# A change to a kernel

A Trainium2 kernel in Tile. Each change is traced through the code before it is run; then its result is given, and at the end why.

## The inputs

From the reference program:

~~~python
D_MODEL = 1024
BATCH = 1
SEQ = 1024
DEPTH = 2
N_MIXERS = 2
N_A = (DEPTH + N_MIXERS - 1) // N_MIXERS
N_B = DEPTH // N_MIXERS
RWKV_HEAD = 64
RWKV_HEADS = D_MODEL // RWKV_HEAD
D_DECAY_LORA = max(32, int(round(1.8 * D_MODEL ** 0.5 / 32)) * 32)
D_AAA_LORA = max(32, int(round(1.8 * D_MODEL ** 0.5 / 32)) * 32)
D_MV_LORA = max(32, int(round(1.3 * D_MODEL ** 0.5 / 32)) * 32)
D_GATE_LORA = max(32, int(round(0.6 * D_MODEL ** 0.8 / 32)) * 32)
GN_EPS = RWKV_HEAD * 1e-5
ATT_HEADS = 16
ATT_HEAD_DIM = D_MODEL // ATT_HEADS
KV_LATENT = 128
IDX_HEADS = 8
IDX_DIM = 64
TOPK_MAX = 256
TOPK_DIV = 4
Q_BLOCK = 128
DSA_PROJ = ATT_HEADS * ATT_HEAD_DIM + KV_LATENT + IDX_HEADS * IDX_DIM + IDX_DIM + IDX_HEADS
REL_BUCKETS = 32
REL_MAX_DIST = 128
FFN_HIDDEN = -(-8 * D_MODEL // (3 * 256)) * 256
DEEPNORM_ALPHA = (2 * DEPTH) ** 0.25
DEEPNORM_BETA = (8 * DEPTH) ** -0.25
LN_EPS = 1e-5
kernel_name = 'hybrid_rwkv7_dsa_deepnorm_adaln'
~~~

The reference program's inputs, by name, type and shape:

~~~text
x: float32 [1, 1024, 1024]
c: float32 [1, 1024]
ada_w: float32 [2, 1024, 6144]
ada_b: float32 [2, 6144]
ln_g: float32 [2, 2, 1024]
ln_b: float32 [2, 2, 1024]
ffn_w_in: float32 [2, 1024, 5632]
ffn_w_out: float32 [2, 2816, 1024]
rwkv_mu: float32 [1, 6, 1024]
rwkv_w_rkv: float32 [1, 3, 1024, 1024]
rwkv_w0: float32 [1, 1024]
rwkv_w1: float32 [1, 1024, 64]
rwkv_w2: float32 [1, 64, 1024]
rwkv_a0: float32 [1, 1024]
rwkv_a1: float32 [1, 1024, 64]
rwkv_a2: float32 [1, 64, 1024]
rwkv_v0: float32 [0, 1024]
rwkv_v1: float32 [0, 1024, 32]
rwkv_v2: float32 [0, 32, 1024]
rwkv_g1: float32 [1, 1024, 160]
rwkv_g2: float32 [1, 160, 1024]
rwkv_k_k: float32 [1, 1024]
rwkv_k_a: float32 [1, 1024]
rwkv_r_k: float32 [1, 16, 64]
rwkv_lnx_g: float32 [1, 1024]
rwkv_lnx_b: float32 [1, 1024]
rwkv_w_out: float32 [1, 1024, 1024]
dsa_w_in: float32 [1, 1024, 1736]
dsa_kv_norm: float32 [1, 128]
dsa_w_uk: float32 [1, 16, 64, 128]
dsa_w_uv: float32 [1, 16, 128, 64]
dsa_w_out: float32 [1, 1024, 1024]
rel_bias: float32 [32, 16]
~~~

## The kernel

This version passes the check below. Parts that the changes do not touch are left out, as marked.

~~~python
import math
from contextlib import ExitStack
import numpy as np
import concourse.bass as bass
import concourse.tile as tile
from concourse import mybir
from concourse._compat import with_exitstack
F32 = mybir.dt.float32
F32R = mybir.dt.float32r
BF16 = mybir.dt.bfloat16
I32 = mybir.dt.int32
I16 = mybir.dt.int16
AF = mybir.ActivationFunctionType
OP = mybir.AluOpType
AX = mybir.AxisListType
PSUM = bass.MemoryType.PSUM
P = 128
T = 1024
D = 1024
KT = D // P
HN = 512
NTT = HN // P
FH = 2816
FT = FH // P
LAG = 2
KAPPA = math.exp(-0.5)
ALPHA = 4.0 ** 0.25
LN_EPS = 1e-5
GN_EPS = 64e-5
RMS_EPS = 1e-6
NEG = -1.0e30
LOWEST = -3.0e38
TOPK = 256
C_ID, C_CEN, C_M, C_M64, C_RST, C_CS, C_CN, C_BLK, C_E4 = 0, 128, 256, 512, 576, 640, 768, 896, 1024
C_ALL = 1025
# ... lines 36 to 62 left out
def dap(ap, off, dims):
    return bass.AP(tensor=ap.tensor, offset=ap.offset + off, ap=[list(d) for d in dims])
@with_exitstack
def trunk(ctx, tc, a, out):
    nc = tc.nc
    S = ctx.enter_context
    def pool(st, name, bufs=1, space=None, side=None):
        kw = {} if space is None else {"space": space}
        if side:
            kw["side"] = side
        return st.enter_context(tc.tile_pool(name=name, bufs=bufs, reuse_waits="tile", **kw))
# ... lines 74 to 76 left out
    def banks(st, name, **bufs):
        cur.append((pool(st, name, space=PSUM), bufs))
        st.callback(cur.pop)
    def psx(tag):
        p, bufs = cur[-1]
        return p.tile([P, 512], F32, tag=tag, bufs=bufs[tag], name="ps" + tag)
# ... lines 83 to 85 left out
    V = nc.vector
    A = nc.scalar
    G = nc.gpsimd
    dma = nc.sync.dma_start
    def act(o, i, f=AF.Identity, **kw):
        return A.activation(o, i, f, **kw)
    lastv = [None]
    def sub(eng, lo, x, hi):
        i = eng.tensor_tensor(lo, x, hi.bitcast(F32), op=OP.subtract)
        if eng is V:
            lastv[0] = i
    def hilo(hi, lo, x, eng=G):
        V.tensor_scalar(hi, x, 1.0, None, op0=OP.mult)
        sub(eng, lo, x, hi)
    def gmul(o, x, y):
        G.tensor_tensor(o, x, y, op=OP.mult)
    cst = cp.tile([P, C_ALL], F32, name="cst")
# ... lines 103 to 106 left out
    vf = cp.tile([P, NV1 + NV2 + 48], F32, name="vf")
    modf = cp.tile([P, 2, 48], F32, name="modf")
    sa = ExitStack()
    banks(sa, "psA", t=2, u=1, g=2, l=3)
    with ExitStack() as st:
        p0 = pool(st, "p0")
        r1 = p0.tile([P, P], F32, name="r1")
        r2 = p0.tile([P, P], F32, name="r2")
        r3 = p0.tile([P, P], F32, name="r3")
# ... lines 116 to 128 left out
        c8 = p0.tile([8, P], F32, name="c8")
        dma(c8, dap(a["c"], 0, [[P, 8], [1, P]]))
        s8 = p0.tile([8, P], F32, name="s8")
        act(s8, c8, AF.Silu)
        pt = pst()
        nc.tensor.transpose(pt[:, 0:NV1], r1[:NV1, :], ident[:NV1, :NV1])
# ... lines 135 to 138 left out
        csr = cp.tile([P, 8, 32], F32, name="csr")
# ... lines 140 to 145 left out
    ommu = cp.tile([P, 48], F32, name="ommu")
    V.tensor_scalar(ommu, mu, -1.0, 1.0, op0=OP.mult, op1=OP.add)
    omka = cp.tile([P, 8], F32, name="omka")
    V.tensor_scalar(omka, kav, -1.0, 1.0, op0=OP.mult, op1=OP.add)
    ones = cp.tile([P, 1], F32, name="ones")
    V.memset(ones, 1.0)
    mhalf = cp.tile([P, 8], F32, name="mhalf")
    V.memset(mhalf, -0.5)
    gne = cp.tile([P, 1], F32, name="gne")
# ... lines 155 to 157 left out
    def wst():
        return wp.tile([P, 1024], F32, tag="wst", bufs=3, name="wst")
    def split(st, n=1024, step=512):
        hi, lo = [], []
        for c in range(0, n, step):
            m = min(step, n - c)
            h_ = wp.tile([P, 512], F32R, tag="whi", bufs=6, name="whi")
            l_ = wp.tile([P, 512], F32R, tag="wlo", bufs=6, name="wlo")
            A.copy(h_[:, :m], st[:, c:c + m])
            sub(low[0], l_[:, :m], st[:, c:c + m], h_[:, :m])
            low.append(low.pop(0))
            hi.append(h_)
            lo.append(l_)
        return hi, lo
    def wcols(w, off, ld, ncol=P):
        st = wst()
        dma(st[:, :KT * ncol].rearrange("p (k n) -> p k n", n=ncol), dap(w, off, [[ld, P], [P * ld, KT], [1, ncol]]))
        kp = 512 // ncol
        hi, lo = split(st, KT * ncol, kp * ncol)
        v = lambda t: [t[k // kp][:, k % kp * ncol:k % kp * ncol + ncol] for k in range(KT)]
        return v(hi), v(lo)
    def wrows(w, k0, nk, col, ld, perm=False):
        st = wst()
        st3 = st[:, :nk * 512].rearrange("p (k n) -> p k n", n=512)
        if perm:
            for b in range(2):
                dma(st3[64 * b:64 * b + 64], dap(w, (k0 + b) * P * ld + col, [[ld, 64], [64 * ld, 2], [1, 512]]))
        else:
            dma(st3, dap(w, k0 * P * ld + col, [[ld, P], [P * ld, nk], [1, 512]]))
        hi, lo = split(st, nk * 512)
        return hi, lo
    def mm3(o, lh, ll, rh, rl, first, last):
        mm(o, lh, rh, start=first, stop=False)
        mm(o, lh, rl, start=False, stop=False)
        mm(o, ll, rh, start=False, stop=last)
    bank = ["g"]
    def proj_fm(w, off, ld, xhi, xlo, ncol=P, c=slice(0, 512)):
        wh, wl = wcols(w, off, ld, ncol)
        o = psx(bank[0])
        for k in range(KT):
            mm3(o[:ncol, c], wh[k], wl[k], xhi[k][:, c], xlo[k][:, c], k == 0, k == KT - 1)
        return o
# ... lines 200 to 214 left out
            pm = tmp()
            A.copy(pm, o)
            mp = pst()
            for i in range(4):
                mm(mp[:, i:i + 1], pm[:, i * P:(i + 1) * P], e4, start=i == 0, stop=True, skip_group_check=True)
            V.tensor_tensor(modf[:, l, j * 4:j * 4 + 4], mp[:, 0:4], adb[l][:, j * 4:j * 4 + 4], op=OP.add)
            yield
    def take(gen, n=1000):
        for _ in range(n):
            if next(gen, gen) is gen:
                return
    es = [slice(0, 64), slice(64, 128)]
    def weave(ga, na, gb, nb):
        ia = ib = 0
        while ga or gb:
            if ga and (not gb or ia * nb <= ib * na):
                ia += 1
                ga = None if next(ga, ga) is ga else ga
            else:
                ib += 1
                gb = None if next(gb, gb) is gb else gb
    def ada_v(l, j, stage, tmp):
        acc = tmp()
        for k2 in range(4):
            st = stage()
            dma(st.rearrange("p (k n) -> p k n", n=512),
                dap(a["ada_w"], l * D * 6 * D + 2 * k2 * P * 6 * D + j * 512, [[6 * D, P], [P * 6 * D, 2], [1, 512]]))
            for i in range(2):
                k = 2 * k2 + i
                if k == 0:
                    V.tensor_scalar(acc, st[:, 0:512], csr[:, 0, 0:1], None, op0=OP.mult)
                else:
                    V.scalar_tensor_tensor(acc, st[:, i * 512:i * 512 + 512], csr[:, k, 0:1], acc, op0=OP.mult, op1=OP.add)
        mp = pst()
        for i in range(4):
            mm(mp[:, i:i + 1], acc[:, i * P:(i + 1) * P], ones, start=i == 0, stop=True, skip_group_check=True)
        V.tensor_tensor(modf[:, l, j * 4:j * 4 + 4], mp[:, 0:4], adb[l][:, j * 4:j * 4 + 4], op=OP.add)
    def ada_done(l, tmp):
        pt = pst()
        nc.tensor.transpose(pt[:48, :P], modf[:, l, :], ident)
        r = tmp()[:48, :P]
        V.tensor_copy(r, pt[:48, :P])
        dma(modd[l], r)
    hsc = cp.tile([P, 4, 8], F32, name="hsc")
    hbi = cp.tile([P, 4, 8], F32, name="hbi")
    def hin_vec(l, s):
        i = 2 * l + s
        sh = modf[:, l, 24 * s:24 * s + 8]
        sc = modf[:, l, 24 * s + 8:24 * s + 16]
        if i == 0:
            V.tensor_scalar(hsc[:, 0, :], sc, 1.0, None, op0=OP.add)
            V.tensor_copy(hbi[:, 0, :], sh)
        else:
            pl, p_s = (i - 1) // 2, (i - 1) % 2
            V.scalar_tensor_tensor(hsc[:, i, :], sc, 1.0, lng(pl, p_s), op0=OP.add, op1=OP.mult)
            V.scalar_tensor_tensor(hbi[:, i, :], sc, 1.0, lnb(pl, p_s), op0=OP.add, op1=OP.mult)
            V.tensor_tensor(hbi[:, i, :], hbi[:, i, :], sh, op=OP.add)
    BW = 384
    bsd = tc.dram_tile([16, P * (BW + 1)], F32, name="bsd")
    def bias_table():
        st = wst()
        rb_, oh_, gr = st[0:32, 0:16], st[0:32, 128:512], st[0:16, 512:896]
        dma(rb_, a["rel_bias"])
        dma(oh_, a["onehot"])
        o = pst()
        mm(o[:16, 0:BW], rb_, oh_, start=True, stop=True)
        V.tensor_copy(gr, o[:16, 0:BW])
        dma(bsd.rearrange("h (q i) -> h q i", i=BW + 1)[:, :, 0:BW], gr[:, None, :].to_broadcast([16, P, BW]))
    with ExitStack() as st:
        ta = pool(st, "ada0")
        take(ada(0, 0, 4, lambda: ta.tile([P, D], F32, tag="ast", bufs=12, name="ast"),
                 lambda: ta.tile([P, 512], F32, tag="pm", bufs=2, name="pm")))
    hin_vec(0, 0)
    zd = [[tc.dram_tile([HN, D], F32, name=f"z{i}_{h}") for h in range(2)] for i in range(3)]
    bkd = [tc.dram_tile([P, KT, 2, HN], F32, name=f"bkd{h}") for h in range(2)]
    vad = [tc.dram_tile([P, 3, KT, HN], F32, name=f"var{h}") for h in range(2)]
    nsd = [tc.dram_tile([KT, P, HN], F32, name=f"nsd{h}") for h in range(2)]
    tsd = [tc.dram_tile([128, 64, 64], F32, name=f"tsd{h}") for h in range(2)]
    t1d = [tc.dram_tile([128, 32, 32], F32, name=f"t1d{h}") for h in range(2)]
    sgd = [tc.dram_tile([160, HN], F32, name=f"sgd{h}") for h in range(2)]
    bod = [tc.dram_tile([P, KT, HN], F32, name=f"bod{h}") for h in range(2)]
    g2d = tc.dram_tile([160, D], F32, name="g2d")
    for e in range(2):
        for b in range(2):
            dma(dap(g2d, e * P + b * 64, [[D, 160], [256, 4], [1, 64]]), dap(a["rwkv_g2"], e * 64 + b * P, [[D, 160], [256, 4], [1, 64]]))
    f1 = cp.tile([P, KT, 16], F32, name="f1")
    f2 = cp.tile([P, KT, 16], F32, name="f2")
    hcar = cp.tile([P, KT], F32, name="hcar")
    def ptile(p1, tag="tmp", bufs=7):
        return p1.tile([P, HN], F32, tag=tag, bufs=bufs, name=tag)
    def mixer(hf, p1, h):
        def mix(m, ft):
            t = ptile(p1)
            act(t, h[ft][:, 1:513], scale=ommu[:, m * 8 + ft:m * 8 + ft + 1])
            V.scalar_tensor_tensor(t, h[ft][:, 0:512], mu[:, m * 8 + ft:m * 8 + ft + 1], t, op0=OP.mult, op1=OP.add)
            return t
        return mix
    def rwkv_head(hf, p1, res):
        h = [p1.tile([P, 513], F32, tag="h", bufs=8, name="h") for _ in range(KT)]
        for ft in range(KT):
            if hf == 0:
                V.memset(h[ft][:, 0:1], 0.0)
            else:
                V.tensor_copy(h[ft][:, 0:1], hcar[:, ft:ft + 1])
        for tt in range(NTT):
            xt = wst()
            dma(xt, a["x"][0, hf * HN + tt * P:hf * HN + tt * P + P, :])
            for q in range(2):
                pt = pst()
                for i in range(4):
                    ft = q * 4 + i
                    nc.tensor.transpose(pt[:, i * P:(i + 1) * P], xt[:, ft * P:(ft + 1) * P], ident)
                for i in range(4):
                    ft = q * 4 + i
                    ho, hi_ = h[ft][:, 1 + tt * P:1 + (tt + 1) * P], pt[:, i * P:(i + 1) * P]
                    if q == 0:
                        act(ho, hi_, scale=hsc[:, 0, ft:ft + 1], bias=hbi[:, 0, ft:ft + 1])
                    else:
                        V.tensor_scalar(ho, hi_, hsc[:, 0, ft:ft + 1], hbi[:, 0, ft:ft + 1], op0=OP.mult, op1=OP.add)
            yield
        if hf == 0:
            for ft in range(KT):
                V.tensor_copy(hcar[:, ft:ft + 1], h[ft][:, 512:513])
        mix = mixer(hf, p1, h)
        lr = lambda: p1.tile([P, 1024], F32, tag="lr", bufs=2, name="lr")
        wa = lr().rearrange("p (k n) -> p k n", n=128)
        dma(wa[:, :, 0:64], dap(a["rwkv_w1"], 0, [[64, P], [64 * P, KT], [1, 64]]))
        dma(wa[:, :, 64:128], dap(a["rwkv_a1"], 0, [[64, P], [64 * P, KT], [1, 64]]))
        ga = lr().rearrange("p (k n) -> p k n", n=128)
        dma(ga, dap(a["rwkv_g1"], 0, [[160, P], [160 * P, KT], [1, 128]]))
        gb_ = p1.tile([P, KT, 32], F32, tag="lr2", name="lr2")
        dma(gb_, dap(a["rwkv_g1"], 128, [[160, P], [160 * P, KT], [1, 32]]))
        pa, pg, pg2 = psx("l"), psx("l"), psx("l")
        for ft in range(KT):
            f, l = ft == 0, ft == KT - 1
            xw, xa, xg = mix(3, ft), mix(4, ft), mix(5, ft)
            mm(pa[0:64, :], wa[:, ft, 0:64], xw, start=f, stop=l, skip_group_check=True)
            mm(pa[64:128, :], wa[:, ft, 64:128], xa, start=f, stop=l, skip_group_check=True)
            mm(pg, ga[:, ft, :], xg, start=f, stop=l)
            mm(pg2[:32, :], gb_[:, ft, :], xg, start=f, stop=l)
            if ft % 2 == 1:
                yield
        tw = ptile(p1, "tw", 1)
        act(tw[0:64, :], pa[0:64, :], AF.Tanh)
        A.copy(tw[64:128, :], pa[64:128, :])
        for src, r0, n in ((pg, 0, 128), (pg2, 128, 32)):
            t = ptile(p1)
            act(t[:n, :], src[:n, :], AF.Sigmoid)
            dma(sgd[hf][r0:r0 + n, :], t[:n, :])
        w2 = lr()
        dma(w2[0:64, :], a["rwkv_w2"][0])
        dma(w2[64:128, :], a["rwkv_a2"][0])
        res += [h, tw, w2]
        yield
    def rwkv_proj(hf, p1, head, between, betweenv):
        tmp = lambda tag="tmp", bufs=7: ptile(p1, tag, bufs)
        h, tw, w2 = head
        mix = mixer(hf, p1, h)
        def mix2(m):
            hi, lo = [], []
            for ft in range(KT):
                t = mix(m, ft)
                hi.append(p1.tile([P, HN], F32R, tag="xs", bufs=20, name="xs"))
                lo.append(p1.tile([P, HN], F32R, tag="xs", bufs=20, name="xs"))
                hilo(hi[ft], lo[ft], t, V if ft % 3 == 2 else G)
            return hi, lo
        dd, av = [], []
        rstb = cst[:, None, C_RST:C_RST + 64].to_broadcast([P, 8, 64])
        rst = tmp("rst", 1)
        V.tensor_copy(rst.rearrange("p (c t) -> p c t", t=64), rstb)
        def low_rank_out():
            for ft in range(KT):
                o = psg()
                mm(o, w2[0:64, ft * P:(ft + 1) * P], tw[0:64, :], start=True, stop=True)
                sg = tmp()
                act(sg, o, AF.Sigmoid, bias=w0[:, ft:ft + 1])
                o = psg()
                mm(o, w2[64:128, ft * P:(ft + 1) * P], tw[64:128, :], start=True, stop=True)
                av.append(p1.tile([P, HN], F32, tag="ak", bufs=16, name="av"))
                act(av[ft], o, AF.Sigmoid, bias=a0[:, ft:ft + 1])
                cs = tmp()
                V.tensor_tensor_scan(cs, rst, sg, 0.0, op0=OP.mult, op1=OP.add)
                c3 = cs.rearrange("p (c t) -> p c t", t=64)
                d = p1.tile([P, 8, 65], F32, tag="d", bufs=8, name="d")
                V.tensor_tensor(d[:, :, 1:65], c3, c3[:, :, 31:32].to_broadcast([P, 8, 64]), op=OP.subtract)
                V.tensor_scalar(d[:, :, 0], c3[:, :, 31], -1.0, None, op0=OP.mult)
                dd.append(d)
        def spill(arr, t):
            if arr in "bk":
                for e in range(2):
                    dma(bkd[hf][64 * e:64 * e + 64, spill.ft, "bk".index(arr) ^ e, :], t[64 * e:64 * e + 64, :])
            else:
                dma(vad[hf][:, "var".index(arr), spill.ft, :], t)
        v3 = lambda t: t.rearrange("p (c t) -> p c t", t=64)
        xh, xl = mix2(1)
        low_rank_out()
        kt, rn = [], []
        def k_rest(ft):
            spill.ft = ft
            kkn = rn[ft]
            act(kkn, kkn, AF.Ln)
            act(kkn, kkn, AF.Exp, scale=-0.5)
            em = p1.tile([P, 8, 65], F32, tag="em", bufs=2, name="em")
            act(em, dd[ft], AF.Exp, scale=KAPPA)
            act(dd[ft], dd[ft], AF.Exp, scale=-KAPPA)
            V.tensor_copy(f1[:, ft, hf * 8:hf * 8 + 8], dd[ft][:, :, 64])
            V.tensor_copy(f2[:, ft, hf * 8:hf * 8 + 8], em[:, :, 0])
            V.scalar_tensor_tensor(kkn, kt[ft], kkv[:, ft:ft + 1], kkn, op0=OP.mult, op1=OP.mult)
            at = tmp("sp", 4)
            V.scalar_tensor_tensor(v3(at), v3(kkn), -1.0, dd[ft][:, :, 0:64], op0=OP.mult, op1=OP.mult)
            spill("a", at)
            V.tensor_tensor(kkn, kkn, av[ft], op=OP.mult)
            bt = tmp("sp", 4)
            V.tensor_tensor(v3(bt), v3(kkn), em[:, :, 1:65], op=OP.mult)
            spill("b", bt)
            G.tensor_scalar(av[ft], av[ft], kav[:, ft:ft + 1], omka[:, ft:ft + 1], op0=OP.mult, op1=OP.add)
            gmul(kt[ft], kt[ft], av[ft])
            k2 = tmp("sp", 4)
            gmul(v3(k2), v3(kt[ft]), em[:, :, 1:65])
            spill("k", k2)
            en = tmp("en", 2)
            for e in range(2):
                r0 = 64 * e
                o = pst()
                for c in range(8):
                    mm(o[r0:r0 + 64, c * 64:c * 64 + 64], at[r0:r0 + 64, c * 64:c * 64 + 64],
                       bt[r0:r0 + 64, c * 64:c * 64 + 64], start=c == 0, stop=True, skip_group_check=True)
                V.tensor_tensor(v3(en)[r0:r0 + 64], v3(o)[r0:r0 + 64],
                                cst[r0:r0 + 64, None, C_M64:C_M64 + 64].to_broadcast([64, 8, 64]), op=OP.mult)
            dma(nsd[hf][ft], en)
        for ft in range(KT):
            o = proj_fm(a["rwkv_w_rkv"], D * D + ft * P, D, xh, xl)
            kt.append(p1.tile([P, HN], F32, tag="ak", bufs=16, name="kt"))
            A.copy(kt[ft], o)
            sq = tmp()
            act(sq, o, AF.Square, scale=kkv[:, ft:ft + 1])
            o = psu()
            mm(o, blk, sq, start=True, stop=True)
            rn.append(tmp())
            V.tensor_scalar(rn[ft], o, 1e-24, None, op0=OP.max)
            between(ft)
            if ft >= LAG:
                k_rest(ft - LAG)
        for ft in range(KT - LAG, KT):
            k_rest(ft)
        xh, xl = mix2(2)
        for ft in range(KT):
            o = proj_fm(a["rwkv_w_rkv"], 2 * D * D + ft * P, D, xh, xl)
            vt = tmp("sp", 4)
            A.copy(vt, o)
            spill.ft = ft
            spill("v", vt)
            betweenv(ft)
        xh, xl = mix2(0)
        for ft in range(KT):
            spill.ft = ft
            vt = tmp()
            dma(vt, vad[hf][:, 0, ft, :])
            o = proj_fm(a["rwkv_w_rkv"], ft * P, D, xh, xl)
            rt = tmp("sp", 4)
            V.tensor_tensor(v3(rt), v3(o), dd[ft][:, :, 1:65], op=OP.mult)
            spill("r", rt)
            rk = tmp()
            V.scalar_tensor_tensor(rk, o, rkv[:, ft:ft + 1], kt[ft], op0=OP.mult, op1=OP.mult)
            o = psu()
            mm(o, blk, rk, start=True, stop=True)
            V.tensor_tensor(vt, vt, o, op=OP.mult)
            for e in range(2):
                dma(bod[hf][64 * (ft % 2):64 * (ft % 2) + 64, ft // 2 * 2 + e, :], vt[64 * e:64 * e + 64, :])
            between(8 + ft)
        between(16)
    def tinv_dve(hf, tp):
        for b in range(2):
            n_ = tp.tile([P, 32, 32], F32, tag="tn", name="tn")
            x_ = tp.tile([P, 32, 32], F32, tag="tx", name="tx")
            for c in range(8):
                dma(n_[16 * c:16 * c + 16], dap(nsd[hf], b * (32 * HN + 32) + c * 64, [[64 * HN, 16], [HN, 32], [1, 32]]))
            V.memset(x_, 0.0)
            V.memset(x_.rearrange("p a b -> p (a b)")[:, 0:1024:33], 1.0)
            for s in range(31):
                m = 31 - s
                t_ = tp.tile([P, 256], F32, tag="tt", bufs=1, name="tt")
                tv = t_[:, :m * (s + 1)].rearrange("p (t j) -> p t j", j=s + 1)
                V.tensor_tensor(tv, n_[:, s + 1:32, s, None].to_broadcast([P, m, s + 1]),
                                x_[:, s, None, 0:s + 1].to_broadcast([P, m, s + 1]), op=OP.mult)
                V.tensor_tensor(x_[:, s + 1:32, 0:s + 1], x_[:, s + 1:32, 0:s + 1], tv, op=OP.add)
                yield
            if b == 0:
                dma(t1d[hf], x_)
            xt = tp.tile([P, 32, 32], F32, tag="tn", name="tn")
            V.tensor_copy(xt, x_.rearrange("p t j -> p j t"))
            dma(dap(tsd[hf], b * (32 * 64 + 32), [[4096, P], [64, 32], [1, 32]]), xt)
            yield
    def tinv_merge(hf, g, tp):
        n1, t1, t2 = (tp.tile([P, 8, 32], F32, tag=f"m{i}", name=f"m{i}") for i in range(3))
        qs = [slice(32 * q, 32 * q + 32) for q in range(4)]
        for q in range(4):
            uq = g * 32 + q * 8
            dma(n1[qs[q]], dap(nsd[hf], (uq % 16 * 64 + 32) * HN + uq // 16 * 64, [[HN, 32], [64 * HN, 8], [1, 32]]))
            dma(t1[qs[q]], dap(t1d[hf], uq * 1024, [[32, 32], [1024, 8], [1, 32]]))
            dma(t2[qs[q]], dap(tsd[hf], uq * 4096 + 32 * 64 + 32, [[64, 32], [4096, 8], [1, 32]]))
        for lh in (n1, t1):
            r_ = tp.tile([P, 8, 32], F32, tag="mr", bufs=2, name="mr")
            for q in range(4):
                o = pst()
                for u in range(8):
                    mm(o[qs[q], u * 32:u * 32 + 32], lh[qs[q], u, :], t2[qs[q], u, :], start=True, stop=True)
                A.copy(r_[qs[q]].rearrange("p a b -> p (a b)"), o[qs[q], :256])
            t2 = r_
        for q in range(4):
            dma(dap(tsd[hf], (g * 32 + q * 8) * 4096 + 32, [[64, 32], [4096, 8], [1, 32]]), r_[qs[q]])
    with ExitStack() as st:
        zp = pool(st, "zp")
        zz = zp.tile([P, 1024], F32, name="zz")
        V.memset(zz, 0.0)
        for hf in range(2):
            dma(dap(tsd[hf], 32 * 64, [[4096, P], [64, 32], [1, 32]]), zz.rearrange("p (a b) -> p a b", b=32))
    with ExitStack() as st:
        tpA = pool(st, "tinvA")
        p1 = pool(st, "proj")
        heads = [[], []]
        hg = [rwkv_head(hf, p1, heads[hf]) for hf in range(2)]
        ti = [tinv_dve(hf, tpA) for hf in range(2)]
        tmp_ = lambda: ptile(p1)
        ad = ada(0, 4, 12, wst, tmp_)
        def betweenv(i):
            take(ti[1], 4)
            if i % 2:
                tinv_merge(0, i // 2, tpA)
        def between0(i):
            if i == 0:
                bias_table()
            if i < 8:
                take(ad, 2)
            if 8 <= i < 16:
                take(hg[1], 1)
        def between1(i):
            if i < 8:
                take(ti[0], 9)
                take(ad, 2)
            elif i == 8:
                take(ad)
                ada_done(0, tmp_)
                hin_vec(0, 1)
            elif i < 16:
                take(ti[1], 9)
            else:
                take(ti[1])
        take(hg[0])
        rwkv_proj(0, p1, heads[0], between0, lambda i: take(ti[0], 0))
        take(hg[1])
        low[:] = [V, G]
        rwkv_proj(1, p1, heads[1], between1, betweenv)
    sa.close()
    low[:] = [V, V, G]
    sb = ExitStack()
    banks(sb, "psB", t=2, u=2, g=2, o=2)
    gbp = pool(ctx, "gb")
    def ln_tiles(l, s, big):
        g = gbp.tile([P, D], F32, tag="G", name="G")
        dma(g, dap(modd[l], (24 * s + 16) * P, [[0, P], [1, D]]))
        if 2 * l + s == 0:
            return g, None, None
        i = 2 * l + s - 1
        lg, lb = big(), big()
        dma(lg, dap(a["ln_g"], i * D, [[0, P], [1, D]]))
        dma(lb, dap(a["ln_b"], i * D, [[0, P], [1, D]]))
        V.tensor_scalar(lg, lg, ALPHA, None, op0=OP.mult)
        V.tensor_scalar(lb, lb, ALPHA, None, op0=OP.mult)
        return g, lg, lb
    def resid(l, s, hf, tt, lnt, r=None):
        held = r is not None
        if not held:
            r = rp[0].tile([P, D], F32, tag="R", bufs=2 if l + s == 0 else 4, name="R")
        i = 2 * l + s
        if i == 0:
            dma(r, a["x"][0, hf * HN + tt * P:hf * HN + tt * P + P, :])
            V.tensor_scalar(r, r, ALPHA, None, op0=OP.mult)
        else:
            if not held:
                dma(r, zd[i - 1][hf][tt * P:tt * P + P, :])
            G.tensor_tensor(r, r, lnt[1], op=OP.mult)
            G.tensor_tensor(r, r, lnt[2], op=OP.add)
        return r
    def evac_y(r, o, n, lnt, tp):
        t = tp()
        V.scalar_tensor_tensor(t, lnt[0][:, n * 512:n * 512 + 512], 1.0, o, op0=OP.add, op1=OP.mult)
        V.tensor_tensor(r[:, n * 512:n * 512 + 512], r[:, n * 512:n * 512 + 512], t, op=OP.add)
    def layernorm(l, s, hf, tt, r, tp):
        st6 = tp.tile([P, 2, 6], F32, tag="st6", bufs=2, name="st6")
        for n in range(2):
            V.bn_stats(st6[:, n, :], r[:, n * 512:n * 512 + 512])
        mv = tp.tile([P, 4], F32, tag="mv", bufs=2, name="mv")
        V.bn_aggr(mv[:, 0:2], st6)
        V.tensor_scalar(mv[:, 1:2], mv[:, 1:2], LN_EPS, None, op0=OP.add)
        G.tensor_tensor(mv[:, 2:3], mv[:, 1:2], mhalf[:, 0:1], op=OP.pow)
        V.scalar_tensor_tensor(mv[:, 3:4], mv[:, 0:1], -1.0, mv[:, 2:3], op0=OP.mult, op1=OP.mult)
        act(r, r, scale=mv[:, 2:3], bias=mv[:, 3:4])
        i = 2 * l + s
        if i == 2:
            pass
        elif i < 3:
            dma(zd[i][hf][tt * P:tt * P + P, :], r)
        else:
            V.tensor_tensor(r, r, fin[0], op=OP.mult)
            V.tensor_tensor(r, r, fin[1], op=OP.add)
            dma(out[0, hf * HN + tt * P:hf * HN + tt * P + P, :], r)
    fin = []
    def out_pair(w, l, s, hf, q, xh, xl, c, lnt, rr, tp, bk, perm=False):
        c = [slice(c + i * P, c + i * P + P) for i in range(2)]
        for n in range(2):
            o = [psx(b) for b in bk[n]]
            for k2 in range(KT // 2):
                wh, wl = wrows(w, 2 * k2, 2, n * 512, D, perm)
                for i in range(2):
                    for j in range(2):
                        k = 2 * k2 + j
                        mm3(o[i], xh[k][:, c[i]], xl[k][:, c[i]], wh[j], wl[j], k == 0, k == KT - 1)
                yield
            for i in range(2):
                evac_y(rr[2 * q + i], o[i], n, lnt, lambda: tp.tile([P, 512], F32, tag="yt", bufs=2, name="yt"))
        for i in range(2):
            layernorm(l, s, hf, 2 * q + i, rr[2 * q + i], tp)
        yield
    def hint():
        return hp.tile([P, HN], F32R, tag="hin", bufs=16, name="hin")
    def big():
        return bp.tile([P, D], F32, tag="z4", bufs=8, name="z4")
    def hin_prep(i, hf, zt=None):
        if zt is None:
            zt = []
            for tt in range(NTT):
                zt.append(big())
                dma(zt[tt], zd[i - 1][hf][tt * P:tt * P + P, :])
        hi, lo = [], []
        for ft in range(KT):
            pt = pst()
            for tt in range(NTT):
                nc.tensor.transpose(pt[:, tt * P:tt * P + P], zt[tt][:, ft * P:ft * P + P], ident)
            t = bp.tile([P, HN], F32, tag="hf32", bufs=2, name="hf32")
            hi.append(hint())
            lo.append(hint())
            act(hi[ft], pt, scale=hsc[:, i, ft:ft + 1], bias=hbi[:, i, ft:ft + 1])
            V.tensor_scalar(t, pt, hsc[:, i, ft:ft + 1], hbi[:, i, ft:ft + 1], op0=OP.mult, op1=OP.add)
            V.tensor_tensor(lo[ft], t, hi[ft].bitcast(F32), op=OP.subtract)
        return hi, lo
    def hin_pair(i, q, zt, hi, lo):
        for f0 in range(0, KT, 2):
            pt = pst()
            for f in range(2):
                for j in range(2):
                    nc.tensor.transpose(pt[:, (2 * f + j) * P:(2 * f + j + 1) * P], zt[2 * q + j][:, (f0 + f) * P:(f0 + f + 1) * P], ident)
            for f in range(2):
                ft, c, o = f0 + f, slice(q * 256, q * 256 + 256), pt[:, f * 256:f * 256 + 256]
                t = bp.tile([P, HN], F32, tag="hf32", bufs=2, name="hf32")[:, 0:256]
                act(hi[ft][:, c], o, scale=hsc[:, i, ft:ft + 1], bias=hbi[:, i, ft:ft + 1])
                V.tensor_scalar(t, o, hsc[:, i, ft:ft + 1], hbi[:, i, ft:ft + 1], op0=OP.mult, op1=OP.add)
                V.tensor_tensor(lo[ft][:, c], t, hi[ft][:, c].bitcast(F32), op=OP.subtract)
    with ExitStack() as st:
# ... lines 674 to 677 left out
        yq_tile = lambda: p2.tile([P, KT, 256], F32, tag="yq", bufs=2, name="yq")
        yqs = {0: yq_tile()}
        ct = [(pc.tile([P, KT, 2, 64], F32, name=f"ctbk{i}"), pc.tile([P, KT, 64], F32, name=f"ctv{i}"),
               pc.tile([P, 2, KT, 2, 64], F32, name=f"ctar{i}")) for i in range(2)]
        ttp = [pc.tile([P, KT, 2, 64], F32, name=f"ttp{i}") for i in range(2)]
        uv = [pc.tile([P, 2, KT, 64], F32, name=f"uv{i}") for i in range(2)]
# ... lines 684 to 688 left out
        s_cur = pc.tile([P, KT, 64], F32, tag="S", bufs=2, name="S")
        V.memset(s_cur, 0.0)
        mask2 = cst[:, None, C_M:C_M + 256].to_broadcast([P, 2, 256])
        def load_chunk(hf, c):
            (cbk, cv, car), tt_ = ct[c % 2], ttp[c % 2]
            t = slice(c * 64, c * 64 + 64)
            fl = lambda v: v.rearrange("p a f t -> p (a f) t")
            dma(fl(cbk), fl(bkd[hf][:, :, :, t]))
            dma(cv, vad[hf][:, 0, :, t])
            for e in range(2):
                dma(fl(car[64 * e:64 * e + 64, :, :, e, :]), fl(vad[hf][64 * e:64 * e + 64, 1:3, :, t]))
            for e in range(2):
                last = dma(tt_[64 * e:64 * e + 64, :, e, :], dap(tsd[hf], (c * 16 + e) * 4096, [[64, 64], [2 * 4096, KT], [1, 64]]))
            return last
        def pre_chunk(hf, c):
            (cbk, cv, car), w_ = ct[c % 2], uv[c % 2]
            g1 = []
            for p in range(0, KT, 2):
# ... lines 707 to 711 left out
                g = pc.tile([P, 2, 256], F32, tag="g1", bufs=8, name="g1")
# ... lines 713 to 715 left out
            for p in range(0, KT, 4):
# ... lines 717 to 719 left out
                b = pc.tile([P, 4, 2, 64], F32, tag="bk", bufs=4, name="bk")
# ... lines 721 to 732 left out
        def chain_chunk(hf, c, g1, bk, yq, state):
# ... lines 734 to 744 left out
            zs = pc.tile([P, KT, 64], F32, tag="zs", bufs=2, name="zs")
# ... lines 746 to 753 left out
            if gc < 15:
# ... lines 755 to 758 left out
                s_new = pc.tile([P, KT, 64], F32, tag="S", bufs=2, name="S")
                fac = pc.tile([P, KT], F32, tag="fac", bufs=2, name="fac")
# ... lines 761 to 773 left out
        def norm(o, y3):
            sq = p2.tile([P, KT, 64], F32, tag="sq", bufs=1, name="sq")
            act(sq.rearrange("p a i -> p (a i)"), o, AF.Square)
            rv = p2.tile([P, KT], F32, tag="rv", bufs=2, name="rv")
            V.tensor_reduce(rv, sq, axis=AX.X, op=OP.add)
            act(rv, rv, AF.Sqrt, scale=1.0 / 64, bias=gne[:, 0:1])
            V.reciprocal(rv, rv)
            yn = p2.tile([P, KT, 64], F32, tag="yn", bufs=1, name="yn")
# ... lines 782 to 786 left out
        def post_q(hf, q, yq, oh, ol):
            t0 = q * 256
            sg = p2.tile([P, 256], F32, tag="sg", bufs=2, name="sg")
            sg2 = p2.tile([32, 256], F32, tag="sg2", bufs=1, name="sg2")
# ... lines 791 to 796 left out
            for ft in range(KT):
                if ft % 2 == 0:
                    bo = p2.tile([P, 2, 256], F32, tag="bo", bufs=3, name="bo")
# ... lines 800 to 803 left out
                r2 = p2.tile([P, 256], F32, tag="r2", bufs=2, name="r2")
                V.scalar_tensor_tensor(r2, yq[:, ft, :], lxg[:, ft:ft + 1], bo[:, ft % 2, :], op0=OP.mult, op1=OP.add)
                V.scalar_tensor_tensor(r2, r2, lxb[:, ft:ft + 1], o, op0=OP.add, op1=OP.mult)
                oh.append(p2.tile([P, 256], F32R, tag="oq", bufs=16, name="oq"))
                ol.append(p2.tile([P, 256], F32R, tag="oq", bufs=16, name="oq"))
# ... lines 809 to 812 left out
        def tail(hf, q, yq):
            oh, ol = [], []
            yield from post_q(hf, q, yq, oh, ol)
            if q == 0:
                lnt[hf] = ln_tiles(0, 0, None)
            rr = {2 * q + i: resid(0, 0, hf, 2 * q + i, lnt[hf]) for i in range(2)}
            yield from out_pair(a["rwkv_w_out"], 0, 0, hf, q, oh, ol, 0, lnt[hf], rr, p2, ("oo", "oo"), True)
# ... lines 820 to 822 left out
        def back(n=1, keep=0):
            with tc.issue_after(gate[0].ins):
                for _ in range(n):
                    while len(bg) > keep and next(bg[0], bg) is bg:
                        bg.pop(0)
        late = []
# ... lines 829 to 831 left out
        for gc in range(17):
# ... lines 833 to 841 left out
            if gc == 16:
# ... lines 843 to 846 left out
                zt = [rz.tile([P, D], F32, tag="R", bufs=4, name="R") for _ in range(NTT)]
                for tt in range(NTT):
                    dma(zt[tt], zd[0][0][tt * P:tt * P + P, :])
            if gc and c % 4 == 0:
                q = gc // 4 - 1
                bg.append(tail(q // 2, q % 2, yqs[q]))
# ... lines 853 to 868 left out
    FG = ((0, 8), (8, 15), (15, 22))
    NPAIR = 5
    def ffn(l, hfs, zt, step=lambda gate: None, x=None, pairs=False):
        with ExitStack() as st:
            tp = pool(st, f"ffn{l}{hfs[0]}")
            yt = lambda: tp.tile([P, 512], F32, tag="yt", bufs=2, name="yt")
            win, wo = a["ffn_w_in"], a["ffn_w_out"]
            bi, bo_ = l * D * 2 * FH, l * FH * D
            def gate_up(j, c, h_, l_):
                og = proj_fm(win, bi + j * P, 2 * FH, *x, c=c)
                sl = tp.tile([P, HN], F32, tag="sl", bufs=2, name="sl")
                act(sl[:, c], og[:, c], AF.Silu)
                ou = proj_fm(win, bi + FH + j * P, 2 * FH, *x, c=c)
                V.tensor_tensor(sl[:, c], sl[:, c], ou[:, c], op=OP.mult)
                hilo(h_[:, c], l_[:, c], sl[:, c], V)
            for hf in hfs:
                for g, (j0, j1) in enumerate(FG):
                    hh, hl = [], []
                    hid = lambda: tp.tile([P, HN], F32R, tag="hid", bufs=16, name="hid")
                    if g == 0 and pairs:
                        for q in range(2):
                            hin_pair(2 * l + 1, q, zt, *x)
# ... lines 891 to 896 left out
                    for j in range(j0 + len(hh), j1):
# ... lines 898 to 900 left out
                        step(hl[-1])
                        if l == 0 and hf == 0 and j >= 4 and j % 2 == 0:
                            ada_v(1, j // 2 - 2, big, yt)
                        if l == 0 and hf == 1 and j < 6 and j % 2 == 0:
                            ada_v(1, 9 + j // 2, big, yt)
                        if l == 0 and hf == 1 and j == 6:
                            ada_done(1, yt)
                            hin_vec(1, 0)
                            hin_vec(1, 1)
                    if g == 0:
                        lnt = ln_tiles(l, 1, big)
                        rr = [resid(l, 1, hf, tt, lnt, zt[tt] if hf == hfs[0] else None) for tt in range(NTT)]
                    if g == 2 and hf != hfs[-1]:
                        x = hin_prep(2 * l + 1, hf + 1)
                    for tt2, n in ([(None, 0), (None, 1)] if g < 2 or l == 0 else [(0, 0), (0, 1), (1, 0), (1, 1)]):
# ... lines 916 to 926 left out
                        for i_, tt in enumerate(tts):
                            evac_y(rr[tt], o[i_], n, lnt, yt)
                        if tt2 is not None and n == 1:
                            if l == 1 and tt2 == 0:
                                fin.clear()
                                for nm in ("ln_g", "ln_b"):
# ... lines 933 to 940 left out
    LDW = 1736
# ... lines 942 to 945 left out
    with kw:
        ak = pool(kw, "attkeep")
        ckvh = ak.tile([P, 8, P], F32R, name="ckvh")
        ckvl = ak.tile([P, 8, P], F32R, name="ckvl")
        ckh = ak.tile([P, T], F32R, name="ckh")
        ckl = ak.tile([P, T], F32R, name="ckl")
        msk = {}
        for b in range(2, 8):
            msk[b] = ak.tile([P, (b + 1) * P], F32, name=f"sc{b}")
        msk[0] = cst[:, C_CN:C_CN + P]
        msk[1] = ak.tile([P, 256], F32, name="mk1")
        V.memset(msk[1][:, 0:128], 0.0)
        V.tensor_copy(msk[1][:, 128:256], cst[:, C_CN:C_CN + P])
        EV = (9, 3)
        def dsa_proj(hf, tp, kih, kil, kvn, step):
            xh, xl = hin_prep(2, hf)
            dt = lambda: tp.tile([P, HN], F32, tag="dt", bufs=3, name="dt")
# ... lines 963 to 969 left out
            wt = tp.tile([P, HN], F32, tag="wt", name="wt")
            act(wt[64:72, :], o[64:72, :], scale=8.0 ** -0.5 / 8.0)
            pt = pst()
            for tt in range(NTT):
                nc.tensor.transpose(pt[:, tt * 8:tt * 8 + 8], wt[64:72, tt * P:tt * P + P], ident[64:72, 64:72])
            wix = tp.tile([P, 32], F32, tag="wix", bufs=2, name="wix")
            V.tensor_copy(wix, pt[:, 0:32])
            qi = []
            for i in range(4):
                o = proj_fm(win, 1152 + i * P, LDW, xh, xl)
                h_ = tp.tile([P, HN], F32R, tag="qi", bufs=8, name="qi")
                l_ = tp.tile([P, HN], F32R, tag="qi", bufs=8, name="qi")
# ... lines 982 to 984 left out
            def latent():
# ... lines 986 to 991 left out
                st_ = tp.tile([P, 12], F32, tag="rms", bufs=2, name="rms")
                jk = tp.tile([P, P], F32, tag="jk", bufs=2, name="jk")
                for tt in range(NTT):
                    act(jk, pt[:, tt * P:tt * P + P], AF.Square, accum_out=st_[:, tt:tt + 1])
                V.tensor_scalar(st_[:, 4:8], st_[:, 0:4], 1.0 / 128, RMS_EPS, op0=OP.mult, op1=OP.add)
                G.tensor_tensor(st_[:, 8:12], st_[:, 4:8], mhalf[:, 0:4], op=OP.pow)
# ... lines 998 to 1009 left out
            def query(ft):
                o = proj_fm(win, ft * P, LDW, xh, xl)
                t = dt()
                A.copy(t, o)
                dma(qd[hf][ft], t)
                step(t)
# ... lines 1016 to 1018 left out
            for b in range(hf * 4, hf * 4 + 4):
# ... lines 1020 to 1024 left out
                for h in range(8):
                    if h % EV[hf] == EV[hf] - 1 and left:
                        query(left.pop(0))
                    r0 = 64 * (h % 2)
                    qh, ql = (q[r0:r0 + 64, tl] for q in qi[h // 2])
                    wcol = wix[:, (b - hf * 4) * 8 + h:(b - hf * 4) * 8 + h + 1]
                    for s0, s1 in zip(cut, cut[1:]):
                        o = psg()
                        mm3(o[:, :s1 - s0], qh, ql, kih[r0:r0 + 64, s0:s1], kil[r0:r0 + 64, s0:s1], True, True)
                        rl = tp.tile([P, 512], F32, tag="rl", bufs=3, name="rl")
                        act(rl[:, :s1 - s0], o[:, :s1 - s0], AF.Relu)
                        if h == 0:
                            e_ = min(s1, n - P)
# ... lines 1038 to 1047 left out
        def topk(hf):
            bl = [b for b in range(hf * 4, hf * 4 + 4) if b >= 2]
            n = len(bl)
            key, fl, cd, gi = (ak.tile([P, n], I32, tag=f"{nm}{hf}", name=nm) for nm in ("key", "fl", "cd", "gi"))
            ct_ = ak.tile([P, n], F32, tag=f"ct{hf}", name="ct_")
# ... lines 1053 to 1069 left out
            def count(src):
                for i, b in enumerate(bl):
                    w = (b + 1) * P
                    V.tensor_scalar(jb[:, :w], src[i], cf[:, i:i + 1], 0.0, op0=OP.is_ge, op1=OP.add, accum_out=ct_[:, i:i + 1])
# ... lines 1074 to 1107 left out
        def hook(gen, per=1, first=True):
            if first:
                next(gen)
            def step(gate):
                with tc.issue_after(lastv[0].ins):
                    take(gen, per)
            return step
        def attention(hf):
            with ExitStack() as st:
# ... lines 1117 to 1119 left out
                def load_q(p):
                    q = tp.tile([P, HN], F32, tag="at", bufs=1, name="at")
                    dma(q, qd[hf][p])
                    qh = tp.tile([P, HN], F32R, tag="qh", bufs=2, name="qh")
                    ql = tp.tile([P, HN], F32R, tag="ql", bufs=2, name="ql")
                    hilo(qh, ql, q)
                    return qh, ql
                def finish(p, rb, oT):
                    rbf = rb.rearrange("p a b -> p (a b)")
                    V.tensor_tensor(rbf, rbf, oT, op=OP.mult)
                    oh.append(hint())
                    ol.append(hint())
                    hilo(oh[p], ol[p], rbf)
                q_, end = load_q(0), None
                for p in range(KT):
                    qh, ql = q_
                    uk = tp.tile([P, P], F32, tag="uk", bufs=1, name="uk")
                    dma(uk, dap(a["dsa_w_uk"], p * P * P, [[P, P], [1, P]]))
                    ukh = tp.tile([P, P], F32R, tag="ukh", bufs=2, name="ukh")
                    ukl = tp.tile([P, P], F32R, tag="ukl", bufs=2, name="ukl")
                    A.copy(ukh, uk)
                    V.tensor_tensor(ukl, uk, ukh.bitcast(F32), op=OP.subtract)
                    uvw = tp.tile([P, 2, 64], F32, tag="uvw", bufs=2, name="uvw")
                    dma(uvw, dap(a["dsa_w_uv"], 2 * p * P * 64, [[64, P], [P * 64, 2], [1, 64]]))
                    bias = tp.tile([P, 2, 256], F32, tag="bias", bufs=2, name="bias")
                    dma(bias, dap(bsd, 2 * p * P * (BW + 1) + 127, [[BW, P], [P * (BW + 1), 2], [1, 256]]))
                    sm = tp.tile([P, 16], F32, tag="sm", bufs=2, name="sm")
                    for e in range(2):
                        r0 = 64 * e
                        if e == 1 and p < KT - 1:
                            q_ = load_q(p + 1)
                        o = psg()
                        mm3(o, ukh[r0:r0 + 64, :], ukl[r0:r0 + 64, :], qh[r0:r0 + 64, :], ql[r0:r0 + 64, :], True, True)
                        lh = tp.tile([P, HN], F32R, tag="lh", bufs=2, name="lh")
                        ll = tp.tile([P, HN], F32R, tag="ll", bufs=2, name="ll")
                        act(lh, o, scale=0.125)
                        V.scalar_tensor_tensor(ll, o, 0.125, lh.bitcast(F32), op0=OP.mult, op1=OP.subtract)
                        lgs = []
                        for bi in range(4):
# ... lines 1159 to 1162 left out
                            mb = tp.tile([P, 256], F32, tag="mb", bufs=3, name="mb")
                            G.tensor_tensor(mb[:, 256 - w:], msk[b][:, n - w:n], bias[:, e, 256 - w:], op=OP.add)
                            lg = big()
                            mx = tp.tile([P, 4], F32, tag="mx", bufs=8, name="mx")
# ... lines 1167 to 1180 left out
                            V.tensor_scalar(mx[:, 3:4], mx[:, k - 1:k], -1.0, None, op0=OP.mult)
                            act(lg[:, :n], lg[:, :n], AF.Exp, bias=mx[:, 3:4], accum_out=sm[:, bi * 2 + e:bi * 2 + e + 1])
                            lgs.append(lg)
                        ola = psu()
                        for s in range(nb[3]):
# ... lines 1186 to 1189 left out
                            ph = tp.tile([P, 512], F32R, tag="ph", bufs=2, name="ph")
                            pl = tp.tile([P, 512], F32R, tag="pl", bufs=2, name="pl")
                            sl_ = slice(b0 * P, 512)
                            A.copy(ph[:, sl_], pt[:, sl_])
                            last = V.tensor_tensor(pl[:, sl_], pt[:, sl_], ph[:, sl_].bitcast(F32), op=OP.subtract)
                            kw_ = dict(skip_group_check=True)
                            mm(ola[:, sl_], ckvh[:, s, :], ph[:, sl_], start=s == 0, stop=False, **kw_)
                            mm(ola[:, sl_], ckvh[:, s, :], pl[:, sl_], start=False, stop=False, **kw_)
                            mm(ola[:, sl_], ckvl[:, s, :], ph[:, sl_], start=False, stop=s == nb[3] - 1, **kw_)
                        if e == 0:
                            if end:
                                with tc.issue_after(last.ins):
                                    finish(*end)
                            oT = psx("x")
                        ols = tp.tile([P, HN], F32, tag="ols", bufs=1, name="ols")
# ... lines 1205 to 1209 left out
                    rc = tp.tile([8, P], F32, tag="rc", bufs=1, name="rc")
                    V.tensor_copy(rc, pt[:8, :P])
                    dma(rcd[hf][p], rc)
                    rb = tp.tile([P, 4, P], F32, tag="rb", name="rb")
# ... lines 1214 to 1216 left out
                finish(*end)
            with ExitStack() as st:
                tp = pool(st, f"atto{hf}")
                lnt = ln_tiles(1, 0, big)
# ... lines 1221 to 1224 left out
        with ExitStack() as st:
            tp = pool(st, "dsaproj")
            kvn = tp.tile([P, P], F32, name="kvn")
            dma(kvn, dap(a["dsa_kv_norm"], 0, [[0, P], [1, P]]))
            kih = tp.tile([P, T], F32R, name="kih")
            kil = tp.tile([P, T], F32R, name="kil")
# ... lines 1231 to 1246 left out
_INS = ['x', 'c', 'ada_w', 'ada_b', 'ln_g', 'ln_b', 'ffn_w_in', 'ffn_w_out', 'rwkv_mu', 'rwkv_w_rkv', 'rwkv_w0', 'rwkv_w1',
        'rwkv_w2', 'rwkv_a0', 'rwkv_a1', 'rwkv_a2', 'rwkv_g1', 'rwkv_g2', 'rwkv_k_k', 'rwkv_k_a', 'rwkv_r_k', 'rwkv_lnx_g',
        'rwkv_lnx_b', 'rwkv_w_out', 'dsa_w_in', 'dsa_kv_norm', 'dsa_w_uk', 'dsa_w_uv', 'dsa_w_out', 'rel_bias']
def kernel(**inputs):
# ... lines 1251 to 1259 left out
    for name, v in arrays.items():
        named[f"in_{name}_dram"] = v
        args[name] = nc.dram_tensor(f"in_{name}_dram", v.shape, mybir.dt.from_np(v.dtype), kind="ExternalInput").ap()
    out = nc.dram_tensor("out_0_dram", (1, T, D), F32, kind="ExternalOutput").ap()
    with _tile.TileContext(nc, schedule_with_timeline_sim=True) as tc:
        trunk(tc, args, out)
    r = _run(nc, [named], core_ids=[0])
    return r.results[0]["out_0_dram"]
~~~

## The check

Each version is built for the chip and then run in the instruction-level simulator with its race detector on. The run must end, and the outputs must be finite and agree with the reference within bounds. A version can fail by a data race, a semaphore race, a deadlock, NaN or inf, wrong values, a read of memory that it has not written, or a refusal by the build. The simulator fills memory that was never written with NaN and refuses most reads of bytes that still belong to an earlier tile. Tile gives a tile its slot at its first write; tiles of one tag take their slots in the order in which the code first writes them, while other ready work may be reordered; a deadlock over slots is found when the kernel is built.

## Change 1, to the kernel above

~~~diff
--- before.py
+++ after.py
@@ -412,8 +412,6 @@
         def k_rest(ft):
             spill.ft = ft
             kkn = rn[ft]
-            act(kkn, kkn, AF.Ln)
-            act(kkn, kkn, AF.Exp, scale=-0.5)
             em = p1.tile([P, 8, 65], F32, tag="em", bufs=2, name="em")
             act(em, dd[ft], AF.Exp, scale=KAPPA)
             act(dd[ft], dd[ft], AF.Exp, scale=-KAPPA)
@@ -442,6 +440,14 @@
                 V.tensor_tensor(v3(en)[r0:r0 + 64], v3(o)[r0:r0 + 64],
                                 cst[r0:r0 + 64, None, C_M64:C_M64 + 64].to_broadcast([64, 8, 64]), op=OP.mult)
             dma(nsd[hf][ft], en)
+        def k_pair(f0):
+            for ft in range(f0, f0 + 2):
+                last = act(rn[ft], rn[ft], AF.Ln)
+            with tc.issue_after(last.ins):
+                for ft in range(f0, f0 + 2):
+                    act(rn[ft], rn[ft], AF.Exp, scale=-0.5)
+                for ft in range(f0, f0 + 2):
+                    k_rest(ft)
         for ft in range(KT):
             o = proj_fm(a["rwkv_w_rkv"], D * D + ft * P, D, xh, xl)
             kt.append(p1.tile([P, HN], F32, tag="ak", bufs=16, name="kt"))
@@ -453,10 +459,9 @@
             rn.append(tmp())
             V.tensor_scalar(rn[ft], o, 1e-24, None, op0=OP.max)
             between(ft)
-            if ft >= LAG:
-                k_rest(ft - LAG)
-        for ft in range(KT - LAG, KT):
-            k_rest(ft)
+            if ft % 2 and ft >= 3:
+                k_pair(ft - 3)
+        k_pair(6)
         xh, xl = mix2(2)
         for ft in range(KT):
             o = proj_fm(a["rwkv_w_rkv"], 2 * D * D + ft * P, D, xh, xl)
~~~

### Trace

1. The diff, hunk by hunk.
 - Hunk 1 removes `act(kkn, kkn, AF.Ln)` and `act(kkn, kkn, AF.Exp, scale=-0.5)` from `k_rest`. It touches `rn[ft]`, tag "tmp" in `p1`, 7 slots of [128, 512] F32.
 - Hunk 2 adds `k_pair(f0)`: two in-place Ln, then, inside `tc.issue_after(last.ins)`, two in-place Exp and `k_rest(f0)`, `k_rest(f0 + 1)`. It touches tags "tmp", "em" (2), "sp" (4), "en" (2), PSUM tag "t" (2) and the DRAM tiles `bkd`, `vad`, `nsd`.
 - Hunk 3 replaces the calls at lag 2 by `if ft % 2 and ft >= 3: k_pair(ft - 3)` and a final `k_pair(6)`. `LAG` is left unused.

2. Index coverage. At ft=0, 1, 2 nothing runs: ft=1 fails `ft >= 3`, and 0 and 2 are even. At ft=3 comes `k_pair(0)`, at ft=5 `k_pair(2)`, at ft=7 `k_pair(4)`, and after the loop `k_pair(6)`. The processed indices are 0,1 | 2,3 | 4,5 | 6,7, each once. At `k_pair(ft - 3)` the list `rn` has ft+1 entries and the highest index read is ft-2, so no index is missing. `kt` has the same length; `av` and `dd` were filled by `low_rank_out()` for all 8.

3. The values. Does `rn` reach its first consumer in the same state? The writer is `V.tensor_scalar(rn[ft], o, 1e-24, None, op0=OP.max)`; then Ln in place, then Exp with scale -0.5, giving the value to the power -1/2. The consumer is `V.scalar_tensor_tensor(kkn, kt[ft], kkv[:, ft:ft + 1], kkn, ...)` with `kkn = rn[ft]`, traced after both. For f0=0 the order is Ln rn0, Ln rn1, Exp rn0, Exp rn1, k_rest(0), k_rest(1). Each Exp follows its own Ln on the same bytes, and Tile records these RAW and WAW pairs from the access history. The arithmetic is unchanged, and the floor 1e-24 keeps the Ln argument positive.

4. ScalarE neighbours. Each Exp on `rn` is now separated from its Ln by another activation at most in trace order; the Trainium skill does not let a queue position stand for visibility of data on its own, but the dependency is on a tile, so Tile emits the needed wait. The Ln and Exp operands are F32 SBUF tiles, with `scale=-0.5` as an immediate, exactly as removed. Regrouping may change table switches; the Trainium skill has the compiler place a load before every activation that needs one, so a set change costs time and not values.

5. The new scheduling edge. Could `tc.issue_after(last.ins)` close a cycle? `last` is bound in the first loop to the value of `act`, which returns `A.activation(...)`; `.ins` is taken from an engine call's result in the same way as `lastv[0].ins`. The edge goes only to instructions of the block on ScalarE: the two `rn` Exp, `act(em, ...)` and `act(dd[ft], ...)` for two indices. Its source is Ln on `rn[f0 + 1]`, which needs `rn[f0 + 1]` from VectorE, which needs `o = psu()` from the `blk` matmul of iteration f0+1. Nothing there waits on any instruction inside the block of the same pair. The VectorE, GpSimd, TensorE and DMA instructions of `k_rest` get no such edge. No direct cycle.

6. Slots of tag "tmp", the real question: do the longer lives of `rn` fill 7 slots? In code order, per iteration, come `sq`, `rn`, and what `between` takes.
 - Before, at iteration ft=2 just ahead of `k_rest(0)`, rn0, rn1, rn2 were held: three.
 - Now, at ft=3 just ahead of `k_pair(0)`, rn0 to rn3 are held: four. At ft=5 it is rn2 to rn5, at ft=7 rn4 to rn7: four again.
 - `sq` ends with `mm(o, blk, sq, ...)`, so at most one is necessary at a time.
 - `ada` takes `pm = tmp()`, ending with the four `mm(mp[:, i:i + 1], pm...)`. Lines of `ada` are partly left out; the printed ones show a single `pm` before the yield.
 That is 4 + 1 + 1 = 6 of 7.

7. Could the demand rise if later iterations run ahead? With rn0 to rn5 held, `sq6` could find no slot. It then waits for whichever held tile is released first, rn0 or the one in the seventh slot. Releasing rn0 needs `k_pair(0)`, which reads nothing made at iteration 4 or later, so it remains ready work and the wait ends. The waiting first write of `sq6` does not block it, since other ready work may be scheduled around it.

8. Does releasing rn0 and rn1 depend on other tags that are themselves held up behind a "tmp" tile? The last use of `rn[ft]` is `V.tensor_tensor(v3(bt), v3(kkn), em[:, :, 1:65], ...)`, needing slots for `at` and `bt`.
 - "sp", 4 slots: k_rest(0) takes at, bt, k2; k_rest(1) takes at, and its bt needs one of the first three back. `at` and `bt` end after their spill DMAs and the `mm(o[r0:r0 + 64, ...], at..., bt...)`; `k2` ends after its spill DMA alone.
 - Those matmuls write `o = pst()`, tag "t", behind any `mp = pst()` of `between(3)`. That `mp` needs a `pm`, which by step 6 finds a slot while rn0 to rn3 are held.
 - `mp` ends with the `modf` add, and `o` with the masked multiply into `en`; `en` ends with `dma(nsd[hf][ft], en)`.
 The chain runs strictly backwards in code order, so no ring forms.

9. Tag "em", 2 slots: the two `k_rest` of a pair use both; the third `em`, from the next pair, waits for k_rest(f0)'s `f2` copy, `bt` and `k2` multiplies. None of these waits on a later pair. Tag "ak": 8 `av` plus 8 `kt` in 16 slots, unchanged; tag "d" unchanged.

10. Between work moved relative to k_rest. At hf=1, `between1` for i<8 takes `ti[0]`, which reads `nsd[0]`, written wholly in the first half. `ti[1]` reads `nsd[1]`; it is first advanced in `betweenv`, in the v phase, after `k_pair(6)` traced the last `dma(nsd[hf][ft], en)`. So every block is written, in trace order, before it is read. `hg[1]` starts at `between0(8)`, also after.

11. `spill.ft`: `k_rest` sets it on entry, before its three spills, and the v loop sets it again before `spill("v", vt)`. The factors `f1[:, ft, hf * 8:...]` and `f2` are indexed by `ft`; the pair order leaves the columns as they were. `dd[ft]` is replaced by its exponential once, before the r phase reads it. In-place `act(dd[ft], ...)` still follows `act(em, dd[ft], ...)`, a tracked WAR on a tile.

12. The next users of "tmp": `mix2(2)` after `k_pair(6)` takes one mix tile at a time. With up to rn4 to rn7 still held there are three slots over, and those four are released by pairs already traced. No stall that lasts.

13. Weighing. No fault was found in values, coverage, DRAM order or scheduling edges. The riskiest new access is the fourth held `rn` tile in "tmp", which closes on `ptile(p1, tag="tmp", bufs=7)` against a need of six; next is the ScalarE edge, closed by `last` being the Ln of the same pair. The remaining doubt is the unseen part of `ada`. The forecast is that the version passes.

Verdict before the run: it passes the check (chance of passing: 92 in 100).

### Result

The version passed the check.

## Why change 1 passed

A near version produced NaN or inf:

~~~text
NonfiniteError: nsd1_235 has 2048 nan elements, 12.5%
~~~

From that version to this one:

~~~diff
--- before.py
+++ after.py
@@ -413,6 +413,4 @@
             spill.ft = ft
             kkn = rn[ft]
-            act(kkn, kkn, AF.Ln)
-            act(kkn, kkn, AF.Exp, scale=-0.5)
             em = p1.tile([P, 8, 65], F32, tag="em", bufs=2, name="em")
             act(em, dd[ft], AF.Exp, scale=KAPPA)
@@ -443,4 +441,12 @@
                                 cst[r0:r0 + 64, None, C_M64:C_M64 + 64].to_broadcast([64, 8, 64]), op=OP.mult)
             dma(nsd[hf][ft], en)
+        def k_pair(f0):
+            for ft in range(f0, f0 + 2):
+                last = act(rn[ft], rn[ft], AF.Ln)
+            with tc.issue_after(last.ins):
+                for ft in range(f0, f0 + 2):
+                    act(rn[ft], rn[ft], AF.Exp, scale=-0.5)
+                for ft in range(f0, f0 + 2):
+                    k_rest(ft)
         for ft in range(KT):
             o = proj_fm(a["rwkv_w_rkv"], D * D + ft * P, D, xh, xl)
@@ -454,11 +460,10 @@
             V.tensor_scalar(rn[ft], o, 1e-24, None, op0=OP.max)
             between(ft)
-            if ft >= LAG:
-                k_rest(ft - LAG)
+            if ft % 2 and ft >= 3:
+                k_pair(ft - 3)
+        k_pair(6)
         xh, xl = mix2(2)
         for ft in range(KT):
             o = proj_fm(a["rwkv_w_rkv"], 2 * D * D + ft * P, D, xh, xl)
-            if ft < LAG:
-                k_rest(KT - LAG + ft)
             vt = tmp("sp", 4)
             A.copy(vt, o)
~~~

The place that could most easily break is the drain of the last blocks against the triangular solve of the second half. `tinv_dve(1, tpA)` issues the eight loads of `nsd[1]` for `b` = 0 before its first yield, and `betweenv(0)` makes it run through `take(ti[1], 4)` at the end of the first v iteration. Those loads span all heads, hence all eight `ft` blocks. `k_pair(6)` stands before `mix2(2)` and the v loop, so both `dma(nsd[hf][6], en)` and `dma(nsd[hf][7], en)` are traced first, and Tile can make the loads wait for them.

The near version drained inside the v loop: `k_rest(KT - LAG + ft)` ran block 6 at `ft` 0 and block 7 only at `ft` 1, one `betweenv` too late. A load takes 16 heads by 32 by 32, or 16384 elements; block 7 is two heads, 2 x 32 x 32 = 2048, which is 12.5%. That is the message's count exactly. The deciding rule comes from the code and the message: a dependency goes by trace order, so a read traced before its write finds unwritten DRAM. The first half is safe either way, since its `betweenv` is `take(ti[0], 0)`.

In the original kernel the loop over `range(KT - LAG, KT)` before `mix2(2)` gave the same protection.

The trace in hindsight. The forecast was right. Step 10 decided it: `ti[1]` is first advanced in `betweenv`, after `k_pair(6)` has traced the last `nsd` store, and that is exactly what the near version broke. Step 13 did not rank this access as the riskiest; it named the fourth held `rn` tile instead. The slot sum of step 6 rested partly on `ada`, whose lines are partly left out; the pass settles that the "tmp" slots suffice and that the `tc.issue_after` edge closes no cycle at build. A chip run is not run.

To carry over. When deferred work that writes a DRAM scratch is regrouped or drained later, find the first advance of each generator that reads the scratch and check that the last block's store is traced before it, for both halves.
